# Rebalancing the stretch between the output projection and the MLP's first seven-product multiply: operand differences, unit transposes, early weight rounding and the first hidden sums

A Trainium2 kernel in raw Bass, reviewed for correctness before it was run.

## The reference

~~~python
import jax, jax.numpy as jnp
from jax import lax
import numpy as np
D_MODEL = 1024
BATCH = 1
SEQ = 1024
DEPTH = 1
CHUNK = 64
LEFT_CHUNKS = 8
BAND = LEFT_CHUNKS + 1
CONV_WIDTH = D_MODEL // 2
CONV_GROUP = 64
CONV_GROUPS = CONV_WIDTH // CONV_GROUP
CONV_K = 3
HEAD_DIM = 64
N_HEADS = (D_MODEL - CONV_WIDTH) // HEAD_DIM
ATTN_WIDTH = N_HEADS * HEAD_DIM
MIX_WIDTH = CONV_WIDTH + ATTN_WIDTH
IN_COLS = 3 * CONV_WIDTH + 3 * ATTN_WIDTH
REL_CLIP = 128
REL_TABLE = (CHUNK - 1) + REL_CLIP + 1
D_FF = 4 * D_MODEL
EPS = 1e-6
NEG_INF = -1e30
kernel_name = "hybrid_conv_chunkattn_block"
def rms_norm(x, g):
    xf = x.astype(jnp.float32)
    y = xf * lax.rsqrt(jnp.mean(xf * xf, axis=-1, keepdims=True) + EPS)
    return (y * g.astype(jnp.float32)).astype(x.dtype)
def group_rms_norm(y, g, group):
    shp = y.shape
    yf = y.astype(jnp.float32).reshape(shp[:-1] + (shp[-1] // group, group))
    yf = yf * lax.rsqrt(jnp.mean(yf * yf, axis=-1, keepdims=True) + EPS)
    return (yf.reshape(shp) * g.astype(jnp.float32)).astype(y.dtype)
def short_gated_conv(b, c, h, w_conv, b_conv):
    u = c * h
    y = lax.conv_general_dilated(
        u, w_conv[:, None, :].astype(u.dtype),
        window_strides=(1,), padding=[(CONV_K - 1, 0)],
        dimension_numbers=("NWC", "WIO", "NWC"),
        feature_group_count=CONV_WIDTH)
    return b * (y + b_conv)
def chunk_band_attention(q, k, v, q_gain, k_gain, rel_bias):
    bsz, s, _ = q.shape
    n = s // CHUNK
    q = q.reshape(bsz, n, CHUNK, N_HEADS, HEAD_DIM)
    k = k.reshape(bsz, n, CHUNK, N_HEADS, HEAD_DIM)
    v = v.reshape(bsz, n, CHUNK, N_HEADS, HEAD_DIM)
    q = rms_norm(q, q_gain)
    k = rms_norm(k, k_gain)
    pad = ((0, 0), (LEFT_CHUNKS, 0), (0, 0), (0, 0), (0, 0))
    kp = jnp.pad(k, pad)
    vp = jnp.pad(v, pad)
    k_band = jnp.concatenate([kp[:, o:o + n] for o in range(BAND)], axis=2)
    v_band = jnp.concatenate([vp[:, o:o + n] for o in range(BAND)], axis=2)
    scores = jnp.einsum("bnqhd,bnkhd->bnhqk", q, k_band).astype(jnp.float32)
    scores = scores * (HEAD_DIM ** -0.5)
    q_idx = jnp.arange(CHUNK)[:, None] + LEFT_CHUNKS * CHUNK
    k_idx = jnp.arange(BAND * CHUNK)[None, :]
    dist = jnp.clip(q_idx - k_idx, -(CHUNK - 1), REL_CLIP) + (CHUNK - 1)
    bias = rel_bias[:, dist].astype(jnp.float32)
    scores = scores + bias[None, None]
    key_chunk = (jnp.arange(n)[:, None] - LEFT_CHUNKS
                 + (jnp.arange(BAND * CHUNK) // CHUNK)[None, :])
    valid = key_chunk >= 0
    scores = jnp.where(valid[None, :, None, None, :], scores, NEG_INF)
    p = jax.nn.softmax(scores, axis=-1).astype(v.dtype)
    o = jnp.einsum("bnhqk,bnkhd->bnqhd", p, v_band)
    return o.reshape(bsz, s, ATTN_WIDTH)
def setup_inputs(seed: int = 0) -> dict:
    key = jax.random.key(seed)
    ks = jax.random.split(key, 16)
    f32 = jnp.float32
    nrm = lambda k, shp, sc: jax.random.normal(k, shp, f32) * sc
    gain = lambda k, shp: 1.0 + 0.01 * jax.random.normal(k, shp, f32)
    return {
        "x": jax.random.normal(ks[0], (BATCH, SEQ, D_MODEL), f32),
        "norm_mix_g": gain(ks[1], (DEPTH, D_MODEL)),
        "w_in": nrm(ks[2], (DEPTH, D_MODEL, IN_COLS), D_MODEL ** -0.5),
        "conv_w": nrm(ks[3], (DEPTH, CONV_K, CONV_WIDTH), CONV_K ** -0.5),
        "conv_b": nrm(ks[4], (DEPTH, CONV_WIDTH), 0.01),
        "q_norm_g": gain(ks[5], (DEPTH, HEAD_DIM)),
        "k_norm_g": gain(ks[6], (DEPTH, HEAD_DIM)),
        "rel_bias": nrm(ks[7], (DEPTH, N_HEADS, REL_TABLE), 0.1),
        "conv_out_g": gain(ks[8], (DEPTH, CONV_WIDTH)),
        "attn_out_g": gain(ks[9], (DEPTH, ATTN_WIDTH)),
        "w_out": nrm(ks[10], (DEPTH, MIX_WIDTH, D_MODEL), MIX_WIDTH ** -0.5),
        "norm_mlp_g": gain(ks[11], (DEPTH, D_MODEL)),
        "w_mlp_in": nrm(ks[12], (DEPTH, D_MODEL, D_FF), D_MODEL ** -0.5),
        "w_mlp_out": nrm(ks[13], (DEPTH, D_FF, D_MODEL), D_FF ** -0.5),
    }
def reference(x, norm_mix_g, w_in, conv_w, conv_b, q_norm_g, k_norm_g, rel_bias,
              conv_out_g, attn_out_g, w_out, norm_mlp_g, w_mlp_in, w_mlp_out):
    c0 = CONV_WIDTH
    a0 = 3 * CONV_WIDTH
    for l in range(DEPTH):
        xn = rms_norm(x, norm_mix_g[l])
        z = jnp.einsum("bsd,dc->bsc", xn, w_in[l])
        gb = z[..., 0:c0]
        gc = z[..., c0:2 * c0]
        hh = z[..., 2 * c0:3 * c0]
        q = z[..., a0:a0 + ATTN_WIDTH]
        k = z[..., a0 + ATTN_WIDTH:a0 + 2 * ATTN_WIDTH]
        v = z[..., a0 + 2 * ATTN_WIDTH:a0 + 3 * ATTN_WIDTH]
        y_conv = short_gated_conv(gb, gc, hh, conv_w[l], conv_b[l])
        y_attn = chunk_band_attention(q, k, v, q_norm_g[l], k_norm_g[l], rel_bias[l])
        y_mix = jnp.concatenate(
            [group_rms_norm(y_conv, conv_out_g[l], CONV_GROUP),
             group_rms_norm(y_attn, attn_out_g[l], HEAD_DIM)], axis=-1)
        x = x + jnp.einsum("bsc,cd->bsd", y_mix, w_out[l])
        xn = rms_norm(x, norm_mlp_g[l])
        hid = jnp.square(jax.nn.relu(jnp.einsum("bsd,df->bsf", xn, w_mlp_in[l])))
        x = x + jnp.einsum("bsf,fd->bsd", hid, w_mlp_out[l])
    return x
_drawn_inputs = setup_inputs
def setup_inputs(seed=0):
    import zlib
    import numpy as np
    out = dict(_drawn_inputs(seed))
    spreads = {}
    factors = {'norm_mix_g': 3.826,
     'conv_b': 64.0,
     'q_norm_g': 8.0,
     'k_norm_g': 8.0,
     'conv_out_g': 58.037,
     'attn_out_g': 56.689,
     'norm_mlp_g': 36.648,
     'rel_bias': 5.814}
    for name, (base, spread) in spreads.items():
        noise = np.random.default_rng([zlib.crc32(name.encode()), seed]).standard_normal(out[name].shape)
        drawn = base * np.exp(spread * noise) if base else spread * noise
        out[name] = __import__('jax').numpy.asarray(drawn.astype(out[name].dtype))
    for name, factor in factors.items():
        out[name] = (out[name] * factor).astype(out[name].dtype)
    return out
~~~

## The kernel before

This version passed the check below.

Parts that the change does not touch are left out, as marked.

~~~python
import concourse.bass as bass
from concourse import mybir
from contextlib import ExitStack
F32 = mybir.dt.float32
F32R = mybir.dt.float32r
ALU = mybir.AluOpType
ACT = mybir.ActivationFunctionType
AX = mybir.AxisListType
P = 128
SEQ = 1024
DM = 1024
FF = 4 * DM
CHUNK = 64
LEFT = 8
CW = DM // 2
HD = 64
NHEAD = CW // HD
NTAB = 192
CLIP = 128
EPS = 1e-6
NEG = -1e30
NT = SEQ // P
KD = DM // P
HALF = 512
NH2 = SEQ // HALF
NPAIR = CW // P
PAIR = P // HD
MAXB = LEFT * CHUNK // P + 1
BANDW = MAXB * P
UNITS = NT * PAIR
NF = FF // (2 * P)
PROD = ("P1", "P2", "P3", "P4", "P5", "P6", "P7")
# ... lines 33 to 38 left out
NBLK = 4
NDUO = NBLK * len(W2_ORDER) * 2
RING = 4
HRING = 3
REVW = BANDW + P - 1
VARY = BANDW - 2 * P
SKEW = REVW - VARY
PASSES = ((0, 0), (0, 1), (1, 0))
HI, LO = 0, 1
CBASE = {"q": 3 * CW, "k": 4 * CW, "v": 5 * CW, "C": CW, "H": 2 * CW, "B": 0}
ORDER = ("q", "k", "v", "C", "H", "B")
NW = len(ORDER)
NSLOT = 3
def build(nc, x, norm_mix_g, w_in, conv_w, conv_b, q_norm_g, k_norm_g, rel_bias,
          conv_out_g, attn_out_g, w_out, norm_mlp_g, w_mlp_in, w_mlp_out, out):
    ctx = ExitStack()
    with ctx:
        BASE = 16512
        KB = 1024
        RA, RB, RC, RD, RE = (BASE + KB * o for o in (0, 64, 96, 128, 192))
# ... lines 59 to 110 left out
        WO_EARLY = NSLOT
        kT = put("kT", [P, 2, SEQ], F32R)
        V = put("V", [P, NT, PAIR, 2, HD], F32R)
# ... lines 114 to 152 left out
        PJ = ctx.enter_context(nc.psum_tensor("PJ", [P, 2, HALF], F32))
        SC = ctx.enter_context(nc.psum_tensor("SC", [P, 2 * HALF], F32))
        PT = ctx.enter_context(nc.psum_tensor("PT", [P, 2 * HALF], F32))
        OS = ctx.enter_context(nc.psum_tensor("OS", [P, 2 * HALF], F32))
        OB, SS = OS[:, 0:HALF], OS[:, HALF:2 * HALF]
        UP, UQ = OB[:, 0:2 * P].rearrange("p (b c) -> p b c", b=2), OB[:, 2 * P:4 * P]
        PJF = PJ[:, :, :].rearrange("p a c -> p (a c)")
        revd = nc.dram_tensor("revd", [NHEAD, REVW], F32, kind="Internal").ap()
        skewd = nc.dram_tensor("skewd", [NHEAD, P, SKEW], F32, kind="Internal").ap()
        hsave = nc.dram_tensor("hsave", [SEQ, DM], F32, kind="Internal").ap().rearrange("(t p) d -> p t d", p=P)
        hidd = nc.dram_tensor("hidd", [7, NF, P, HALF], F32, kind="Internal").ap()
# ... lines 164 to 179 left out
        s = {n: ctx.enter_context(nc.semaphore(n)) for n in names}
        PRIMED = 3
# ... lines 182 to 184 left out
        x_in = [ctx.enter_context(nc.semaphore(f"x_in{i}")) for i in range(NT)]
        raw_in = [ctx.enter_context(nc.semaphore(f"raw_in{i}")) for i in range(2)]
        wor_in = [ctx.enter_context(nc.semaphore(f"wor_in{i}")) for i in range(KD)]
        xr_in = [ctx.enter_context(nc.semaphore(f"xr_in{i}")) for i in range(NT)]
        w1_in = [ctx.enter_context(nc.semaphore(f"w1_in{i}")) for i in range(2)]
        hr_in = [ctx.enter_context(nc.semaphore(f"hr_in{i}")) for i in range(HRING)]
        sp_out = {k: ctx.enter_context(nc.semaphore(f"sp_{k}"))
# ... lines 192 to 198 left out
        N_B = NPAIR * NW
        POOL_WO = (0, 1, 2, 3, 5)
        VEC_WO = (4, 6, 7)
        G = 2 * NW
        FIRST, SECOND = slice(HALF, SEQ), slice(0, HALF)
# ... lines 204 to 224 left out
        BANKS = [(OB, PJ[:, 0], PJ[:, 1]), (SS, SC[:, 0:HALF], SC[:, HALF:SEQ])]
        BANK_OF = {"P1": 0, "P2": 0, "P6": 1, "P5": 1, "P3": 1, "P7": 2, "P4": 2}
        def duo(n):
            half_, k = ((FIRST, 0), (FIRST, 4), (SECOND, 4), (SECOND, 0))[n % RING]
            return [[ring[:, a, k + 2 * b:k + 2 * b + 2, half_] for b in range(2)] for a in range(2)]
        HID_OF = {"P1": "h11", "P6": "s2", "P2": "h21", "P5": "s1", "P7": "s3", "P3": "s4", "P4": "h22"}
        HIDD = {k: i for i, k in enumerate(("h11", "h21", "h22", "s1", "s2", "s3", "s4"))}
        W2_SRC = {"P1": b11, "P6": t2, "P2": b21, "P5": b11, "P7": b12, "P3": b22, "P4": b21}
        TS_FOR = {"P6": (0, 2), "P5": None, "P7": (4, 5), "P4": (6, 7)}
        SETS = [(PT[:, :], OS[:, :]), (PJF, SC[:, :])]
        ACC_OF = {"P2": 0, "P3": 1, "P4": 2, "P7": 3, "P1": 4, "P6": 5, "P5": 6}
        UNITS_T = ([("x", t) for t in range(4)] + [("b", 4), ("b", 5), ("b", 6), ("u", 4), ("v", 4), ("u", 5), ("b", 7),
                    ("v", 5), ("u", 6), ("v", 6), ("u", 7), ("v", 7)])
        NPROD2 = NBLK * len(W2_ORDER)
        def unit_bank(n):
            return (PT, SC)[n % 2]
        def unit_out(n, hl):
            kind, t = UNITS_T[n]
            if kind == "x":
                return actT[:, hl, :, col(t)]
            if kind == "b":
                return actT[:, hl, 4:8, col(t)]
            a = 0 if kind == "u" else 2
            return xt[:, a:a + 2, hl, :, (t - 4) * P:(t - 3) * P]
        def unit_in(n):
            kind, t = UNITS_T[n]
            if kind == "x":
                return unit_bank(n)[:, :].rearrange("p (k c) -> p k c", c=P)
            if kind == "b":
                return unit_bank(n)[:, 0:HALF].rearrange("p (k c) -> p k c", c=P)
            return unit_bank(n)[:, :].rearrange("p (a k c) -> p a k c", a=2, c=P)
        def where(n):
            q = n // 2
            return q // 7, W2_ORDER[q % 7], n % 2
        block = ctx.enter_context(nc.Block())
        @block.sync
        def _(sp):
            def load_in(it, w, more=0):
                cols = bass.ds(it * P + (CBASE[ORDER[w]] + more * P), P)
                sp.dma_start(raw_k[:, w % 2], w_in_t[:, :, cols]).then_inc(raw_in[w % 2], 16)
            for t in range(NT):
                sp.dma_start(xin[:, t, :], x_t[:, t, :]).then_inc(x_in[t], 16)
                if t == 0:
                    sp.dma_start(gB[:, :], bass.AP(norm_mix_g.tensor, 0, [[0, P], [1, DM]])).then_inc(s["g_in"], 16)
                if t in (1, 3):
                    load_in(0, t // 2)
# ... lines 271 to 295 left out
            for t in range(NT):
# ... lines 297 to 302 left out
                sp.dma_start(h[:, t, :], x_t[:, t, :]).then_inc(xr_in[t], 16)
            sp.dma_start(gB[:, :], bass.AP(norm_mlp_g.tensor, 0, [[0, P], [1, DM]])).then_inc(s["g_again"], 16)
            for t in range(NT):
                sp.wait_ge(s["hadd_done"], 2 * t + 2)
                sp.dma_start(hsave[:, t, :], h[:, t, :]).then_inc(s["h_outA" if t < 4 else "h_outB" if t < 6 else "h_outC"], 16)
                if t == 5:
                    sp.wait_ge(s["xs_done"], NT + 6)
                    sp.wait_ge(s["h_outB"], 32)
                    load_w1(1)
            def spill(key, i, tile, sem, value, out_sem=None):
                sp.wait_ge(s[sem], value)
                sp.dma_start(hidd[HIDD[key], i], tile).then_inc(sp_out[out_sem or key], 16)
# ... lines 315 to 336 left out
            def spill_last(i):
                spill("h21", i, h21[:, :], "h21_done", i + 1)
                spill("s4", i, hs[:, 3], "hs_done", 4 * i + 4)
            sp.wait_ge(s["tr_done"], NT + len(UNITS_T))
            load_w2(b11, 0, 0, 0, "b11_in")
            for i in range(NF):
# ... lines 343 to 354 left out
                if i == NF - 1:
                    sp.wait_ge(s["q1_done"], W1_AT[("P2", i)] + 1)
                    load_w2(b22, 0, 1, 1, "b22_in")
                    sp.wait_ge(s["w1lo_done"], W1_AT[("P3", i)] + 1)
                    load_w2(b12, 0, 0, 1, "b12_in")
                    sp.wait_ge(s["w1lo_done"], W1_AT[("P4", i)] + 1)
# ... lines 361 to 365 left out
            spill("h22", NF - 1, h22[:, :], "h22_done", NF)
            sp.wait_ge(s["q1_done"], W1_AT[("P5", NF - 1)] + 1)
            load_acc(0)
            load_hid(5)
# ... lines 370 to 392 left out
        def _(pool):
            nc.gpsimd.memset(ident[:, :], 0.0).then_inc(s["consts"], 1)
            pool.wait_ge(s["consts"], 1)
            nc.gpsimd.affine_select(out=ident[:, :], in_=ident[:, :], compare_op=ALU.not_equal, fill=1.0, base=0,
                                    pattern=[[-1, P]], channel_multiplier=1).then_inc(s["consts"], 1)
            with pool.Fori(0, NPAIR) as it:
                for w in range(NW):
                    sl = w % NSLOT
                    pool.wait_ge(raw_in[w % 2], it * (NW // 2 * 16) + 16 * (w // 2 + 1))
                    wait_alone(pool, s["proj_done"], it * G + (PRIMED + (w + 1 if w >= NSLOT else w - 2)))
                    nc.gpsimd.tensor_copy(wsl[:, sl, HI], raw_k[:, w % 2]).then_inc(s["whi_done"], 1)
                    pool.wait_ge(s["whi_done"], it * NW + (w + 1))
                    nc.gpsimd.tensor_tensor(wsl[:, sl, LO], raw_k[:, w % 2], wsl[:, sl, HI].bitcast(F32),
                                            ALU.subtract).then_inc(s["w_ready"], 1)
                    if w == 2:
                        pool.wait_ge(s["sqh_done"], it * 6 + 2)
                        nc.gpsimd.tensor_tensor(sql[:, 1], sq[:, 1], sqh[:, 1].bitcast(F32), ALU.subtract
                                                ).then_inc(s["sqlk_done"], 1)
                        pool.wait_ge(s["hi_done"], it * 4 + 1)
                        nc.gpsimd.tensor_tensor(qT[:, LO, half(0)], zs[:, 0], qT[:, HI, half(0)].bitcast(F32),
                                                ALU.subtract).then_inc(s["qlo_done"], 1)
            for k in POOL_WO:
                pool.wait_ge(s["wohi_done"], k + 1)
                nc.gpsimd.tensor_tensor(wo[:, k, LO, :].rearrange("p (a c) -> p a c", a=2), woraw[:, 2 * k:2 * k + 2, 0:HALF],
                                        wo[:, k, HI, :].rearrange("p (a c) -> p a c", a=2).bitcast(F32), ALU.subtract
                                        ).then_inc(s["woq_ready"], 1)
            def w1_sum(i, j):
# ... lines 420 to 423 left out
                if j == 0:
                    pool.wait_ge(w1_in[i % 2], 16 * (i // 2 + 1))
                if j in (1, 3):
                    pool.wait_ge(s["st_done"], 4 * i + (1 if j == 1 else 2))
                if i:
                    pool.wait_ge(s["w1lo_done"], W1_AT[(("P5", "P6", "P7", "P3")[j], i - 1)] + 1)
                    if j == 1:
                        pool.wait_ge(s["st_done"], 4 * i)
                nc.gpsimd.tensor_tensor(wsum[:, j], x0, x1, op).then_inc(s["st_done"], 1)
            def w1_lo(n):
                name, i = W1_ORDER[n]
                pool.wait_ge(s["w1hi_done"], n + 1)
                nc.gpsimd.tensor_tensor(w1_slot(name, LO), w1_operand(name, i), w1_slot(name, HI).bitcast(F32), ALU.subtract
                                        ).then_inc(s["w1lo_done"], 1)
            for n, (name, i) in enumerate(W1_ORDER):
                if (name, i) == ("P6", 0):
                    pool.wait_ge(s["xs_done"], 2 * NT)
                    pool.wait_ge(s["h_outC"], 32)
                if name == "P6":
                    w1_sum(i, 0)
                    w1_sum(i, 1)
                if name == "P7":
                    w1_sum(i, 2)
                w1_lo(n)
                if name == "P5":
                    w1_sum(i, 3)
            def w2_sum(b, j, d):
                c = slice(2 * d, 2 * d + 2)
                if j == 0:
                    pool.wait_ge(s["b12_in"], 16 * (b + 1))
                    nc.gpsimd.tensor_tensor(b11[:, c], b12[:, c], b11[:, c], ALU.subtract).then_inc(s["ts_done"], 1)
                if j == 1:
                    if b == 0 and d == 0:
                        pool.wait_ge(s["q1_done"], W1_AT[("P7", NF - 1)] + 1)
                    pool.wait_ge(s["b22_in"], 16 * (b + 1))
                    pool.wait_ge(s["ts_done"], 8 * b + 2 * d + 1)
                    nc.gpsimd.tensor_tensor(t2[:, c], b22[:, c], b11[:, c], ALU.subtract).then_inc(s["ts_done"], 1)
                if j == 2:
                    nc.gpsimd.tensor_tensor(b12[:, c], b22[:, c], b12[:, c], ALU.subtract).then_inc(s["ts_done"], 1)
                if j == 3:
                    nc.gpsimd.tensor_tensor(b21[:, c], b21[:, c], t2[:, c], ALU.subtract).then_inc(s["ts_done"], 1)
            for n in range(NDUO):
                b, name, d = where(n)
# ... lines 467 to 471 left out
                if name == "P3":
                    w2_sum(b, 3, d)
                pool.wait_ge(s["wh2_done"], n + 1)
                nc.gpsimd.tensor_tensor(duo(n)[1][LO], W2_SRC[name][:, 2 * d:2 * d + 2], duo(n)[1][HI].bitcast(F32),
                                        ALU.subtract).then_inc(s["wl2_done"], 1)
        GROUPS = (("q", 0), ("k", 0), ("v", 0), ("q", 1), ("k", 1), ("v", 1),
                  ("C", 0), ("H", 0), ("B", 0), ("C", 1), ("H", 1), ("B", 1))
        QKGROUP = (0, 1, 3, 4)
        TURN = (-1, 0, 2, 3, 4, 6)
        OTURN = (5, 9)
        LAST_OTURN = 7
        NLEAD = 4
        REST = (G - NLEAD) * 3 * KD
        FILL = (14,) * 8 + (15,) * 8
        FILL_LAST = (14,) * 12 + (12, 12, 0, 0)
# ... lines 487 to 493 left out
        def _(act):
# ... lines 495 to 498 left out
            def x_stats(t):
# ... lines 500 to 504 left out
                act.activation(sdx[:, t:t + 1], ssx[:, t:t + 1], ACT.Sqrt, bias=eps[:, 0:1],
                               scale=1.0 / DM).then_inc(s["sdx_done"], 1)
            def x_hi(t):
                act.wait_ge(s["tr_done"], t + 1)
                act.activation(actT[:, HI, :, t * P:(t + 1) * P],
                               (SC, PT)[t % 2][:, :].rearrange("p (k c) -> p k c", c=P), ACT.Copy).then_inc(s["xhi_done"], 1)
# ... lines 511 to 547 left out
            def exps(it, u):
                L = P * keys(u)
# ... lines 550 to 552 left out
            def pt_hi(it, u):
                L = P * keys(u)
# ... lines 555 to 574 left out
            def ym_hi(t):
                act.activation(actT[:, HI, :, col(t)], ymix[:, t], ACT.Copy).then_inc(s["ymhi_done"], 1)
            def wo_hi(k):
                act.wait_ge(wor_in[k], 16)
# ... lines 579 to 667 left out
            iteration(NPAIR - 1, True)
            def unit_hi(n):
                act.wait_ge(s["tr_done"], NT + n + 1)
                if UNITS_T[n] == ("u", 4):
                    act.wait_ge(s["wlast_done"], 1)
                act.activation(unit_out(n, HI), unit_in(n), ACT.Copy).then_inc(s["xhi_done"], 1)
            def w1_hi(n):
                name, i = W1_ORDER[n]
                if name in ("P1", "P2", "P4"):
                    act.wait_ge(w1_in[i % 2], 16 * (i // 2 + 1))
                else:
                    act.wait_ge(s["st_done"], 4 * i + {"P5": 1, "P6": 2, "P7": 3, "P3": 4}[name])
                if i:
                    act.wait_ge(s["q1_done"], W1_AT[(name, i - 1)] + 1)
                elif name in ("P5", "P3", "P4"):
                    act.wait_ge(s["wlast_done"], 1)
                else:
                    act.wait_ge(s["h_outA"], 64)
                    act.wait_ge(s["xs_done"], NT + 4)
                act.activation(w1_slot(name, HI), w1_operand(name, i), ACT.Copy).then_inc(s["w1hi_done"], 1)
            def p1_copy(i):
                act.wait_ge(s["q1_done"], W1_AT[("P1", i)] + 1)
                if i >= 2:
                    act.wait_ge(s["c12_done"], i - 1)
                act.activation(p1s(i), BANKS[i % 2][0], ACT.Copy).then_inc(s["p1s_done"], 1)
            for t in range(NT):
                if t == NT - 1:
                    p1_copy(0)
                act.wait_ge(s["hadd_done"], 2 * t + 2)
                act.wait_ge(s["ym_ready"], t + 1)
                act.activation(ymix[:, t].rearrange("p k c -> p (k c)"), h[:, t, :], ACT.Square,
                               accum_out=ssx[:, t:t + 1]).then_inc(s["ssx_done"], 1)
                act.wait_ge(s["ssx_done"], NT + t + 1)
                act.activation(sdx[:, t:t + 1], ssx[:, t:t + 1], ACT.Sqrt, bias=eps[:, 0:1],
                               scale=1.0 / DM).then_inc(s["sdx_done"], 1)
                if t + 4 < NT:
                    ym_hi(t + 4)
                if t >= 1:
                    unit_hi(t - 1)
                if t in (5, 6):
                    w1_hi(t - 5)
            for n, k in ((7, 2), (8, 3), (9, None), (10, None), (11, 4), (12, None), (13, 5), (14, None), (15, 6)):
                unit_hi(n)
                if n == 9:
                    p1_copy(1)
                if k is not None:
                    w1_hi(k)
            def squared(tile, at, rsem, ssem, count):
                act.activation(tile, tile, ACT.Relu).then_inc(s[rsem], 1)
                act.wait_ge(s[rsem], count)
                act.activation(tile, tile, ACT.Square).then_inc(s[ssem], 1)
            def sq11(i):
                act.wait_ge(s["q1_done"], W1_AT[("P2", i)] + 1)
                if i == 0:
                    act.wait_ge(s["tr_done"], NT + len(UNITS_T))
                if i >= 2:
                    act.wait_ge(s["hs_done"], 4 * (i - 2) + 3)
                    act.wait_ge(sp_out[f"h11_{i % 2}"], 16 * (i // 2))
                act.activation(h11[:, i % 2], BANKS[i % 2][0], ACT.Relu).then_inc(s["r11_done"], 1)
# ... lines 727 to 734 left out
            def duo_hi(n):
                b, name, d = where(n)
                if n < RING:
                    act.wait_ge(s["q1_done"], W1_AT[(("P1", "P2", "P3", "P4")[n], NF - 1)] + 1)
                    if n == 3:
                        act.wait_ge(s["c12_done"], NF)
# ... lines 741 to 744 left out
                if name in ("P1", "P2", "P3"):
                    act.wait_ge(s[{"P1": "b11_in", "P2": "b21_in", "P3": "b22_in"}[name]], 16 * (b + 1))
                else:
                    act.wait_ge(s["ts_done"], 8 * b + {"P6": 2 * d + 2, "P5": 2 * d + 1, "P7": 5 + d, "P4": 7 + d}[name])
                act.activation(duo(n)[1][HI], W2_SRC[name][:, 2 * d:2 * d + 2], ACT.Copy).then_inc(s["wh2_done"], 1)
            NQ = len(W1_ORDER)
            for g in range(1, NQ + 1):
# ... lines 752 to 758 left out
                if g < NQ:
                    act.wait_ge(s["q1_done"], g + 1)
                if name in ("P5", "P3", "P4") and g >= 4:
                    sq_other({"P5": "c22", "P3": "c12", "P4": "c21"}[name], i)
# ... lines 763 to 769 left out
        def _(dve):
# ... lines 771 to 784 left out
            def x_scale(t):
# ... lines 786 to 788 left out
                vec.scalar_tensor_tensor(xin[:, t, :], xin[:, t, :], rsx[:, t:t + 1], gB[:, :],
                                         ALU.mult, ALU.mult).then_inc(s["xs_done"], 1)
            def lo_part(t, cols, banks=(SC, PT)):
                vec.tensor_tensor(actT[:, LO, :, cols], banks[t % 2][:, :].rearrange("p (k c) -> p k c", c=P),
                                  actT[:, HI, :, cols].bitcast(F32), ALU.subtract).then_inc(s["xlo_done"], 1)
            dve.wait_ge(s["g_in"], 16)
            for t in range(NT):
# ... lines 796 to 799 left out
            def squares_lo(it, n):
                dve.wait_ge(s["sqh_done"], it * 6 + (n + 1))
                vec.tensor_tensor(sql[:, n % 2], sq[:, zbuf(n)], sqh[:, n % 2].bitcast(F32), ALU.subtract
                                  ).then_inc(s["sql_done"], 1)
            def inverse(it, n, part=None, extra=0):
                b = zbuf(n)
                c = slice(0, HALF) if part is None else slice(part * (HALF // 2), (part + 1) * (HALF // 2))
# ... lines 807 to 815 left out
            def qk_lo(it, n):
                dst = (qT, kT)[n % 2]
                dve.wait_ge(s["hi_done"], it * 4 + (n + 1))
                vec.tensor_tensor(dst[:, LO, half(n // 2)], zs[:, n % 2], dst[:, HI, half(n // 2)].bitcast(F32),
                                  ALU.subtract).then_inc(s["qklo_done"], 1)
            def conv_gate(it, n):
                g = 7 + 3 * n
# ... lines 823 to 861 left out
            def scores(it, u):
                L = P * keys(u)
# ... lines 864 to 868 left out
            def pt_lo(it, u):
                L = P * keys(u)
# ... lines 871 to 1020 left out
            dve.wait_ge(s["prm_in"], 16 * 10)
            vec.tensor_scalar(gqk[:, 0:1], gqk[:, 0:1], HD ** -0.5, None, ALU.mult).then_inc(s["prm_g"], 1)
            dve.wait_ge(s["prm_g"], 1)
            inverse(0, 0, 0, extra=1)
# ... lines 1025 to 1028 left out
            v_lo(0, 0)
            qk_lo(0, 1)
            with dve.Fori(0, NPAIR - 1) as it:
                iteration(it, False)
            iteration(NPAIR - 1, True)
            def unit_lo(n):
                dve.wait_ge(s["xhi_done"], NT + n + 1)
                vec.tensor_tensor(unit_out(n, LO), unit_in(n), unit_out(n, HI).bitcast(F32), ALU.subtract
                                  ).then_inc(s["xlo_done"], 1)
            def parts(t):
                x = ymix[:, t].rearrange("p k c -> p (k c)")
                return x[:, 0:HALF], x[:, HALF:DM]
            def t13(q):
                (xa, xb), (ya, yb) = parts(q), parts(4 + q)
                dve.wait_ge(s["xs_done"], NT + 5 + q)
                dve.wait_ge(s["tr_done"], NT + q + 1)
                vec.tensor_tensor(xa, ya, xa, ALU.subtract).then_inc(s["tt_done"], 1)
                dve.wait_ge(s["tt_done"], 4 * q + 1)
                vec.tensor_tensor(ya, yb, ya, ALU.subtract).then_inc(s["tt_done"], 1)
            def t24(q):
                (xa, xb), (ya, yb) = parts(q), parts(4 + q)
                dve.wait_ge(s["tr_done"], NT + UNITS_T.index(("b", 4 + q)) + 1)
                dve.wait_ge(s["tt_done"], 4 * q + 2)
                vec.tensor_tensor(yb, yb, xa, ALU.subtract).then_inc(s["tt_done"], 1)
                dve.wait_ge(s["tt_done"], 4 * q + 3)
                vec.tensor_tensor(xb, xb, yb, ALU.subtract).then_inc(s["tt_done"], 1)
            for t in range(NT):
                dve.wait_ge(xr_in[t], 16)
                for a in range(2):
                    if t == NT - 1 and a == 1:
                        dve.wait_ge(s["wlast_done"], 1)
                    else:
                        dve.wait_ge(s["proj_done"], PRIMED + G * NPAIR + 2 * t + a + 1)
                    vec.tensor_tensor(h[:, t, half(a)], SC[:, half(a)] if t == 1 else PJ[:, a], h[:, t, half(a)], ALU.add).then_inc(s["hadd_done"], 1)
                if t + 4 < NT:
                    ym_lo(t + 4)
                if t == 0:
                    dve.wait_ge(s["g_again"], 16)
                dve.wait_ge(s["sdx_done"], NT + t + 1)
                vec.reciprocal(rsx[:, t:t + 1], sdx[:, t:t + 1]).then_inc(s["rsx_done"], 1)
                dve.wait_ge(s["rsx_done"], NT + t + 1)
                vec.scalar_tensor_tensor(ymix[:, t].rearrange("p k c -> p (k c)"), h[:, t, :], rsx[:, t:t + 1], gB[:, :],
                                         ALU.mult, ALU.mult).then_inc(s["xs_done"], 1)
                if t < 4 and t >= 1:
                    unit_lo(t - 1)
                if t >= 4:
                    unit_lo(t - 1)
                    if t >= 5:
                        t24(t - 5)
                    t13(t - 4)
            for n in range(7, len(UNITS_T)):
                unit_lo(n)
                if n == 10:
                    t24(3)
            def post(g):
                name, i = W1_ORDER[g]
                a, b, c = BANKS[i % 2]
                if name in ("P6", "P5", "P3", "P4"):
                    dve.wait_ge(s["q1_done"], g + 1)
                if name == "P6":
                    dve.wait_ge(s["p1s_done"], i + 1)
                    vec.tensor_tensor(u2[:, i % 2], b, p1s(i), ALU.add).then_inc(s["u2_done"], 1)
                if name == "P5":
                    vec.tensor_tensor(u4[:, :], b, p1s(i), ALU.add).then_inc(s["u4_done"], 1)
                    dve.wait_ge(s["u4_done"], i + 1)
                    if i:
                        dve.wait_ge(sp_out["h22"], 16 * i)
                    vec.tensor_tensor(h22[:, :], c, u4[:, :], ALU.add).then_inc(s["c22_done"], 1)
                if name == "P3":
                    vec.tensor_tensor(h12[:, :], b, p1s(i), ALU.add).then_inc(s["c12_done"], 1)
                if name == "P4":
                    if i:
                        dve.wait_ge(sp_out["h21"], 16 * i)
                    vec.tensor_tensor(h21[:, :], c, u2[:, i % 2], ALU.add).then_inc(s["c21_done"], 1)
            def hid_sums(i):
                dve.wait_ge(s["h12_done"], i + 1)
                dve.wait_ge(s["h22_done"], i + 1)
                dve.wait_ge(s["h11_done"], i + 1)
                for j, (x0, x1, op) in enumerate(((h12[:, :], h22[:, :], ALU.add), (hs[:, 0], h11[:, i % 2], ALU.subtract),
                                                  (h11[:, i % 2], h12[:, :], ALU.subtract))):
                    if j == 1:
                        dve.wait_ge(s["hs_done"], 4 * i + 1)
                    if i:
                        dve.wait_ge(sp_out[f"s{j + 1}"], 16 * i)
                    vec.tensor_tensor(hs[:, j], x0, x1, op).then_inc(s["hs_done"], 1)
            def hid_sum4(i):
                dve.wait_ge(s["h21_done"], i + 1)
                dve.wait_ge(s["hs_done"], 4 * i + 2)
                if i:
                    dve.wait_ge(sp_out["s4"], 16 * i)
                vec.tensor_tensor(hs[:, 3], h21[:, :], hs[:, 1], ALU.subtract).then_inc(s["hs_done"], 1)
            def duo_lo(n):
                dve.wait_ge(s["hh2_done"], n + 1)
# ... lines 1122 to 1135 left out
                    else:
                        vec.tensor_tensor(dst, src, dst, ALU.add).then_inc(s["dr_done"], 1)
            def fold(j, k, before):
                if before:
                    dve.wait_ge(s["fin_done"], before)
                vec.tensor_tensor(acc[:, j], acc[:, j], acc[:, k], ALU.add).then_inc(s["fin_done"], 1)
            NQ = len(W1_ORDER)
            for g in range(NQ):
                post(g)
                if g >= 10 and W1_ORDER[g - 2][0] == "P3":
                    hid_sums(W1_ORDER[g - 2][1])
                if g >= 11 and W1_ORDER[g - 1][0] == "P4":
                    hid_sum4(W1_ORDER[g - 1][1])
                if g in (NQ - 5, NQ - 4):
                    duo_lo(g - (NQ - 5))
            duo_lo(2)
            duo_lo(3)
            hid_sums(NF - 1)
            hid_sum4(NF - 1)
# ... lines 1155 to 1175 left out
        def _(pe):
# ... lines 1177 to 1179 left out
            def x_transpose(t):
                pe.wait_ge(s["xs_done"], t + 1)
                if t >= 2:
                    pe.wait_ge(s["xlo_done"], t - 1)
                bank = (SC, PT)[t % 2]
                for k in range(KD):
                    last = nc.tensor.transpose(bank[:, k * P:(k + 1) * P], xin[:, t, k * P:(k + 1) * P], ident[:, :])
                last.then_inc(s["tr_done"], 1)
            def group_product(it, g, r, first=False, cols=slice(0, HALF)):
                kind, hf = GROUPS[g]
# ... lines 1190 to 1207 left out
            def sum_squares(it, n, extra=0):
                if n == 1:
                    pe.wait_ge(s["sqlk_done"], it + 1)
                else:
                    pe.wait_ge(s["sql_done"], it * 5 + (0, None, 1, 2, 3, 4)[n] + 1)
                pe.wait_ge(s["ss_read"], it * 8 + (TURN[n] + 2 + extra))
                mm(SS[:, :], ones[:, :], sqh[:, n % 2], start=True, stop=False)
# ... lines 1215 to 1270 left out
            def w_out_both(k, tiles=(0, 1)):
                for t in tiles:
                    if k == 0:
                        pe.wait_ge(s["ym_ready"], t + 1)
                    if t == 0:
                        mine, sem = (POOL_WO, "woq_ready") if k in POOL_WO else (VEC_WO, "wo_ready")
                        pe.wait_ge(s[sem], mine.index(k) + 1)
                    for hf in range(2):
                        w_out_products(t, hf, k)
# ... lines 1280 to 1383 left out
            iteration(NPAIR - 1, True)
            def unit_transpose(n):
                kind, t = UNITS_T[n]
                bank = unit_bank(n)
                if n >= 2:
                    pe.wait_ge(s["xlo_done"], NT + n - 1)
                if kind == "x" or kind == "b":
                    pe.wait_ge(s["xs_done"], NT + t + 1)
                    src = [ymix[:, t, k, :] for k in range(0 if kind == "x" else 4, KD)]
                else:
                    pe.wait_ge(s["tt_done"], 4 * (t - 4) + 4)
                    first, second = ((t - 4, 0), (t, 4)) if kind == "u" else ((t, 0), (t - 4, 4))
                    src = [ymix[:, a, c + k, :] for a, c in (first, second) for k in range(4)]
                for j, x_ in enumerate(src):
                    last = nc.tensor.transpose(bank[:, j * P:(j + 1) * P], x_, ident[:, :])
                last.then_inc(s["tr_done"], 1)
            def product(n):
                name, i = W1_ORDER[n]
                out_ = BANKS[i % 2][BANK_OF[name]]
                pe.wait_ge(s["w1lo_done"], n + 1)
                if name == "P1":
                    if i == 0:
                        pe.wait_ge(s["xlo_done"], NT + 4)
                        pe.wait_ge(s["oq_done"], NPAIR * UNITS // 2)
                    elif i == 1:
                        pe.wait_ge(s["ss_read"], NPAIR * 8 + 2)
# ... lines 1410 to 1413 left out
                if name == "P6":
                    if i < 2:
                        pe.wait_ge(s["xlo_done"], NT + len(UNITS_T))
                        pe.wait_ge(s["hadd_done"], 2 * NT)
                    else:
                        pe.wait_ge(s["c12_done"], i - 1)
                if name == "P7" and i >= 2:
                    pe.wait_ge(s["c21_done"], i - 1)
                if name in ("P5", "P3", "P4"):
                    pe.wait_ge(s[{"P5": "u2_done", "P3": "u4_done", "P4": "c22_done"}[name]], i + 1)
                for r in range(12):
                    k, (a, b) = r // 3, PASSES[r % 3]
                    last = mm(out_, w1_slot(name, a)[:, k], moving(name, b, k), start=(r == 0 and name in ("P1", "P6", "P7")),
                              stop=(r == 11), skip_group_check=True)
                last.then_inc(s["q1_done"], 1)
            for t in range(2, NT):
                pe.wait_ge(s["ym_ready"], t + 1)
                for hf in range(2):
                    pe.wait_ge(s["hadd_done"], 2 * t - 1 + hf if t > 2 else 1 + hf)
                    for k in range(KD):
                        w_out_products(t, hf, k)
                    if t == 2 and hf == 0:
                        unit_transpose(0)
                    if t == NT - 1 and hf == 0:
                        product(0)
                unit_transpose(t - 1)
            def duo_products(n, tiles=range(4)):
                q, d = n // 2, n % 2
                name = W2_ORDER[q % 7]
                hid_, w_ = duo(n)
                pe.wait_ge(s["hl2_done"], n + 1)
                pe.wait_ge(s["wl2_done"], n + 1)
                if d == 0:
                    if q == 0:
                        pe.wait_ge(s["r11_done"], NF)
# ... lines 1449 to 1452 left out
                        pe.wait_ge(s["dr_done"], 2 * (q - 1))
                for p in tiles:
                    out_ = SETS[q % 2][p // 2][:, half(p % 2)]
                    for r in range(6):
                        j, (a, b) = r // 3, PASSES[r % 3]
                        last = mm(out_, hid_[a][:, j, p * P:(p + 1) * P], w_[b][:, j, :],
                                  start=(r == 0 and d == 0 and name in ("P1", "P6", "P7")), stop=(r == 5 and d == 1),
                                  skip_group_check=True)
                return last
            for n, units in ((1, (7, 8)), (2, (9, 10, 11)), (3, (12, 13, 14, 15))):
                product(n)
                for u in units:
                    unit_transpose(u)
            for n in range(4, len(W1_ORDER) - 2):
                product(n)
            duo_products(0).then_inc(s["d2_done"], 1)
            product(len(W1_ORDER) - 2)
            product(len(W1_ORDER) - 1)
            for n in range(1, NDUO - 2):
                duo_products(n).then_inc(s["d2_done"], 1)
            for p in range(4):
                duo_products(NDUO - 2, (p,))
                duo_products(NDUO - 1, (p,)).then_inc(s["d2_done"], 1)
_INS = ["x", "norm_mix_g", "w_in", "conv_w", "conv_b", "q_norm_g", "k_norm_g", "rel_bias",
        "conv_out_g", "attn_out_g", "w_out", "norm_mlp_g", "w_mlp_in", "w_mlp_out"]
def kernel(**inputs):
# ... lines 1479 to 1483 left out
    for name in _INS:
        a = np.ascontiguousarray(inputs[name])
        arrays[f"in_{name}"] = a
        args.append(nc.dram_tensor(f"in_{name}", a.shape, mybir.dt.from_np(a.dtype), kind="ExternalInput").ap())
    args.append(nc.dram_tensor("out_0", (1, SEQ, DM), F32, kind="ExternalOutput").ap())
# ... lines 1489 to 1492 left out
~~~

## The change

The change shortens the handover from the output projection to the MLP. Pool takes over the token-block differences for the first three tile pairs, and the Vector engine keeps only the last pair. The transpose of unit 6 and the rounding of the third weight operand move up into the last projection tile, and the early products are split in halves with unit transposes between them, so that PE, ACT and the Vector engine wait less on each other. The first hidden sums now run just after `u4` of the second column block, with an explicit wait that protects `h12`.

~~~diff
--- before.py
+++ after.py
@@ -232,10 +232,10 @@
         W2_SRC = {"P1": b11, "P6": t2, "P2": b21, "P5": b11, "P7": b12, "P3": b22, "P4": b21}
         TS_FOR = {"P6": (0, 2), "P5": None, "P7": (4, 5), "P4": (6, 7)}
         SETS = [(PT[:, :], OS[:, :]), (PJF, SC[:, :])]
         ACC_OF = {"P2": 0, "P3": 1, "P4": 2, "P7": 3, "P1": 4, "P6": 5, "P5": 6}
-        UNITS_T = ([("x", t) for t in range(4)] + [("b", 4), ("b", 5), ("b", 6), ("u", 4), ("v", 4), ("u", 5), ("b", 7),
-                    ("v", 5), ("u", 6), ("v", 6), ("u", 7), ("v", 7)])
+        UNITS_T = ([("x", t) for t in range(4)] + [("b", 4), ("b", 5), ("b", 6), ("u", 4), ("v", 4), ("u", 5), ("v", 5),
+                    ("b", 7), ("u", 6), ("v", 6), ("u", 7), ("v", 7)])
         NPROD2 = NBLK * len(W2_ORDER)
         def unit_bank(n):
             return (PT, SC)[n % 2]
         def unit_out(n, hl):
@@ -252,8 +252,11 @@
                 return unit_bank(n)[:, :].rearrange("p (k c) -> p k c", c=P)
             if kind == "b":
                 return unit_bank(n)[:, 0:HALF].rearrange("p (k c) -> p k c", c=P)
             return unit_bank(n)[:, :].rearrange("p (a k c) -> p a k c", a=2, c=P)
+        def parts(t):
+            x = ymix[:, t].rearrange("p k c -> p (k c)")
+            return x[:, 0:HALF], x[:, HALF:DM]
         def where(n):
             q = n // 2
             return q // 7, W2_ORDER[q % 7], n % 2
         block = ctx.enter_context(nc.Block())
@@ -434,9 +437,23 @@
                 name, i = W1_ORDER[n]
                 pool.wait_ge(s["w1hi_done"], n + 1)
                 nc.gpsimd.tensor_tensor(w1_slot(name, LO), w1_operand(name, i), w1_slot(name, HI).bitcast(F32), ALU.subtract
                                         ).then_inc(s["w1lo_done"], 1)
+            def t1234(q):
+                (xa, xb), (ya, yb) = parts(q), parts(4 + q)
+                pool.wait_ge(s["xs_done"], NT + 5 + q)
+                pool.wait_ge(s["tr_done"], NT + q + 1)
+                nc.gpsimd.tensor_tensor(xa, ya, xa, ALU.subtract).then_inc(s["tt_done"], 1)
+                pool.wait_ge(s["tt_done"], 4 * q + 1)
+                nc.gpsimd.tensor_tensor(ya, yb, ya, ALU.subtract).then_inc(s["tt_done"], 1)
+                pool.wait_ge(s["tr_done"], NT + UNITS_T.index(("b", 4 + q)) + 1)
+                pool.wait_ge(s["tt_done"], 4 * q + 2)
+                nc.gpsimd.tensor_tensor(yb, yb, xa, ALU.subtract).then_inc(s["tt_done"], 1)
+                pool.wait_ge(s["tt_done"], 4 * q + 3)
+                nc.gpsimd.tensor_tensor(xb, xb, yb, ALU.subtract).then_inc(s["tt_done"], 1)
             for n, (name, i) in enumerate(W1_ORDER):
+                if n < 3:
+                    t1234(n)
                 if (name, i) == ("P6", 0):
                     pool.wait_ge(s["xs_done"], 2 * NT)
                     pool.wait_ge(s["h_outC"], 32)
                 if name == "P6":
@@ -692,8 +709,10 @@
                 act.activation(p1s(i), BANKS[i % 2][0], ACT.Copy).then_inc(s["p1s_done"], 1)
             for t in range(NT):
                 if t == NT - 1:
                     p1_copy(0)
+                    w1_hi(2)
+                    unit_hi(6)
                 act.wait_ge(s["hadd_done"], 2 * t + 2)
                 act.wait_ge(s["ym_ready"], t + 1)
                 act.activation(ymix[:, t].rearrange("p k c -> p (k c)"), h[:, t, :], ACT.Square,
                                accum_out=ssx[:, t:t + 1]).then_inc(s["ssx_done"], 1)
@@ -701,15 +720,15 @@
                 act.activation(sdx[:, t:t + 1], ssx[:, t:t + 1], ACT.Sqrt, bias=eps[:, 0:1],
                                scale=1.0 / DM).then_inc(s["sdx_done"], 1)
                 if t + 4 < NT:
                     ym_hi(t + 4)
-                if t >= 1:
+                if 1 <= t < NT - 1:
                     unit_hi(t - 1)
                 if t in (5, 6):
                     w1_hi(t - 5)
-            for n, k in ((7, 2), (8, 3), (9, None), (10, None), (11, 4), (12, None), (13, 5), (14, None), (15, 6)):
+            for n, k in ((7, None), (8, 3), (9, None), (10, None), (11, 4), (12, None), (13, 5), (14, None), (15, 6)):
                 unit_hi(n)
-                if n == 9:
+                if n == 10:
                     p1_copy(1)
                 if k is not None:
                     w1_hi(k)
             def squared(tile, at, rsem, ssem, count):
@@ -1034,15 +1053,13 @@
             def unit_lo(n):
                 dve.wait_ge(s["xhi_done"], NT + n + 1)
                 vec.tensor_tensor(unit_out(n, LO), unit_in(n), unit_out(n, HI).bitcast(F32), ALU.subtract
                                   ).then_inc(s["xlo_done"], 1)
-            def parts(t):
-                x = ymix[:, t].rearrange("p k c -> p (k c)")
-                return x[:, 0:HALF], x[:, HALF:DM]
             def t13(q):
                 (xa, xb), (ya, yb) = parts(q), parts(4 + q)
                 dve.wait_ge(s["xs_done"], NT + 5 + q)
                 dve.wait_ge(s["tr_done"], NT + q + 1)
+                dve.wait_ge(s["tt_done"], 4 * q)
                 vec.tensor_tensor(xa, ya, xa, ALU.subtract).then_inc(s["tt_done"], 1)
                 dve.wait_ge(s["tt_done"], 4 * q + 1)
                 vec.tensor_tensor(ya, yb, ya, ALU.subtract).then_inc(s["tt_done"], 1)
             def t24(q):
@@ -1055,8 +1072,9 @@
             for t in range(NT):
                 dve.wait_ge(xr_in[t], 16)
                 for a in range(2):
                     if t == NT - 1 and a == 1:
+                        unit_lo(6)
                         dve.wait_ge(s["wlast_done"], 1)
                     else:
                         dve.wait_ge(s["proj_done"], PRIMED + G * NPAIR + 2 * t + a + 1)
                     vec.tensor_tensor(h[:, t, half(a)], SC[:, half(a)] if t == 1 else PJ[:, a], h[:, t, half(a)], ALU.add).then_inc(s["hadd_done"], 1)
@@ -1070,16 +1088,14 @@
                 vec.scalar_tensor_tensor(ymix[:, t].rearrange("p k c -> p (k c)"), h[:, t, :], rsx[:, t:t + 1], gB[:, :],
                                          ALU.mult, ALU.mult).then_inc(s["xs_done"], 1)
                 if t < 4 and t >= 1:
                     unit_lo(t - 1)
-                if t >= 4:
+                if 4 <= t < NT - 1:
                     unit_lo(t - 1)
-                    if t >= 5:
-                        t24(t - 5)
-                    t13(t - 4)
+            t13(3)
             for n in range(7, len(UNITS_T)):
                 unit_lo(n)
-                if n == 10:
+                if UNITS_T[n] == ("b", 7):
                     t24(3)
             def post(g):
                 name, i = W1_ORDER[g]
                 a, b, c = BANKS[i % 2]
@@ -1089,13 +1105,17 @@
                     dve.wait_ge(s["p1s_done"], i + 1)
                     vec.tensor_tensor(u2[:, i % 2], b, p1s(i), ALU.add).then_inc(s["u2_done"], 1)
                 if name == "P5":
                     vec.tensor_tensor(u4[:, :], b, p1s(i), ALU.add).then_inc(s["u4_done"], 1)
+                    if i == 1:
+                        hid_sums(0)
                     dve.wait_ge(s["u4_done"], i + 1)
                     if i:
                         dve.wait_ge(sp_out["h22"], 16 * i)
                     vec.tensor_tensor(h22[:, :], c, u4[:, :], ALU.add).then_inc(s["c22_done"], 1)
                 if name == "P3":
+                    if i:
+                        dve.wait_ge(s["hs_done"], 4 * i - 1)
                     vec.tensor_tensor(h12[:, :], b, p1s(i), ALU.add).then_inc(s["c12_done"], 1)
                 if name == "P4":
                     if i:
                         dve.wait_ge(sp_out["h21"], 16 * i)
@@ -1141,9 +1161,9 @@
                 vec.tensor_tensor(acc[:, j], acc[:, j], acc[:, k], ALU.add).then_inc(s["fin_done"], 1)
             NQ = len(W1_ORDER)
             for g in range(NQ):
                 post(g)
-                if g >= 10 and W1_ORDER[g - 2][0] == "P3":
+                if g >= 12 and W1_ORDER[g - 2][0] == "P3":
                     hid_sums(W1_ORDER[g - 2][1])
                 if g >= 11 and W1_ORDER[g - 1][0] == "P4":
                     hid_sum4(W1_ORDER[g - 1][1])
                 if g in (NQ - 5, NQ - 4):
@@ -1396,9 +1416,9 @@
                     src = [ymix[:, a, c + k, :] for a, c in (first, second) for k in range(4)]
                 for j, x_ in enumerate(src):
                     last = nc.tensor.transpose(bank[:, j * P:(j + 1) * P], x_, ident[:, :])
                 last.then_inc(s["tr_done"], 1)
-            def product(n):
+            def product(n, rows=range(12)):
                 name, i = W1_ORDER[n]
                 out_ = BANKS[i % 2][BANK_OF[name]]
                 pe.wait_ge(s["w1lo_done"], n + 1)
                 if name == "P1":
@@ -1420,13 +1440,14 @@
                 if name == "P7" and i >= 2:
                     pe.wait_ge(s["c21_done"], i - 1)
                 if name in ("P5", "P3", "P4"):
                     pe.wait_ge(s[{"P5": "u2_done", "P3": "u4_done", "P4": "c22_done"}[name]], i + 1)
-                for r in range(12):
+                for r in rows:
                     k, (a, b) = r // 3, PASSES[r % 3]
                     last = mm(out_, w1_slot(name, a)[:, k], moving(name, b, k), start=(r == 0 and name in ("P1", "P6", "P7")),
                               stop=(r == 11), skip_group_check=True)
-                last.then_inc(s["q1_done"], 1)
+                if rows.stop == 12:
+                    last.then_inc(s["q1_done"], 1)
             for t in range(2, NT):
                 pe.wait_ge(s["ym_ready"], t + 1)
                 for hf in range(2):
                     pe.wait_ge(s["hadd_done"], 2 * t - 1 + hf if t > 2 else 1 + hf)
@@ -1435,9 +1456,11 @@
                     if t == 2 and hf == 0:
                         unit_transpose(0)
                     if t == NT - 1 and hf == 0:
                         product(0)
-                unit_transpose(t - 1)
+                        unit_transpose(6)
+                if t < NT - 1:
+                    unit_transpose(t - 1)
             def duo_products(n, tiles=range(4)):
                 q, d = n // 2, n % 2
                 name = W2_ORDER[q % 7]
                 hid_, w_ = duo(n)
@@ -1458,12 +1481,15 @@
                         last = mm(out_, hid_[a][:, j, p * P:(p + 1) * P], w_[b][:, j, :],
                                   start=(r == 0 and d == 0 and name in ("P1", "P6", "P7")), stop=(r == 5 and d == 1),
                                   skip_group_check=True)
                 return last
-            for n, units in ((1, (7, 8)), (2, (9, 10, 11)), (3, (12, 13, 14, 15))):
-                product(n)
-                for u in units:
-                    unit_transpose(u)
+            for n, u in ((1, 7), (2, 9), (3, 11)):
+                unit_transpose(u)
+                product(n, range(6))
+                unit_transpose(u + 1)
+                product(n, range(6, 12))
+            for u in (13, 14, 15):
+                unit_transpose(u)
             for n in range(4, len(W1_ORDER) - 2):
                 product(n)
             duo_products(0).then_inc(s["d2_done"], 1)
             product(len(W1_ORDER) - 2)
~~~

## The check

The check is the build for the chip, then a run in the instruction-level simulator with its race detector on. The run must end, and the outputs must be finite and agree with the reference within bounds. The ways it can end:

A. it passes
B. a data race: two accesses to the same memory (SBUF, PSUM or DRAM) that nothing orders, a PSUM bank conflict among them
C. a semaphore race: a wait that different increments can meet, or an increment or clear that is not ordered with a wait and can change what the wait sees
D. deadlock or hang: instructions wait on each other for ever, whether the build finds the cycle, the simulator stops, or the run times out
E. NaN or inf turns up in an output or on the way
F. wrong values: finite, but they differ from the reference by more than the check allows
G. a read of memory that was never written or still holds another tile's data, or an access out of bounds
H. the build refuses the kernel: no space, an operand or instruction that the hardware rules do not allow, or a check of the builder such as low-precision accumulation
I. the chip stops the program with an error

## The review, before the run

`W1_ORDER` is not shown. The Pool self-waits in `w1_sum` and the two-slot `u2` suggest P1,P2 (i=0), P1,P2 (i=1), then P6_0 P7_0 P5_0 P6_1 P3_0 P7_1 P4_0 P5_1. The old guards `g >= 10` and `g >= 11` fit this, with P3_0 at 8, P4_0 at 10 and P5_1 at 11.

**`tt_done`, now from two engines.** Pool makes increments 1..12 in `t1234(0..2)` and waits for at most 11. The Vector engine waits `dve.wait_ge(s["tt_done"], 4 * q)`, which is 12, before adding 13..16. PE waits for 4, 8, 12 and 16, so no value can be met by the wrong increment.

**`ymix` under Pool.** Tile 4+q is written at `xs_done` NT+5+q, and `t1234` waits for that. `xa` and `xb` are overwritten after x unit q (`tr_done` NT+q+1). `yb` is overwritten after its b unit (NT+5, NT+6, NT+7). Each dependent step waits on the previous count. In-place subtraction already occurs in `w2_sum`.

**Cycle through Pool.** `w1_lo(0)` now sits behind unit 4, `w1_lo(1)` behind unit 5 and `w1_lo(2)` behind unit 6. PE issues unit 4 at t=5 and unit 5 at t=6. Unit 6 follows `product(0)`, which needs only `w1lo_done` 1. There is no cycle.

**Last projection tile.**
- ACT waits `q1_done` 1, then `w1_in[1]`, then `tr_done` NT+7. `load_w1(1)` needs only `xs_done` NT+6 and `h_outB`, both reachable before t=7 finishes.
- DVE runs `unit_lo(6)` before the last add, and PE's (7,1) projection needs only `hadd_done` 14.
- Unit 6 overwrites `actT` at `col(6)`, whose projection reads precede the transpose on PE.
- The early `w1_hi(2)`, P1 with i=1, reuses its slot only after `q1_done` 1.

**Units and PSUM.** Units 0..15 are each issued once, in the same order on PE, ACT and DVE. The wait `xlo_done >= NT+n-1` releases the PT or SC pair from unit n-2. Unit 10 (v5) uses PT and unit 11 (b7) uses the first half of SC, matching `unit_in`. `t24(3)` follows `unit_lo(11)`. It supplies 16 before unit 14, and units 12 and 13 need only 12.

**Split products.** Only r=0 starts a group. Only the half with `rows.stop == 12` increments `q1_done`. The transposes in between use PT and SC, while products 1..3 use the OB and SS banks, so no `has_written` bit of an open sum is cleared; the Trainium skill's PSUM page limits that clear to the bank written. `p1_copy(1)` needs product 2, which ends after unit 10. ACT reaches the copy after `unit_hi(10)`, before product 3 needs it.

**Hidden sums, the least trustworthy place.**
- Moving `hid_sums(0)` into P5 of i=1 is safe only if that post comes no later than `hid_sum4(0)`, which waits `hs_done` 2 on the same queue. With P5_1 at 11 the post runs first, then `hid_sum4(0)` at the same g. Had P5_1 come later, DVE would block itself.
- The ACT results it waits for belong to products 1, 6 and 8 and need nothing from `u4` of i=1.
- `h22` is overwritten only after the `hs_done` 1 wait inside `hid_sums`, so its old reader has finished.
- `h12` loses its indirect ordering through `u4_done`. The new wait 4i-1 equals 4(i-1)+3, the third sum of the previous block, and restores it.
- `h11` is still guarded by `hs_done` 4(i-2)+3.
- `g >= 12` drops only the old call for block 0. The next P3 comes later, and the final block is still handled after the loop.

**Build and numerics.** `parts` moves to the shared scope after `ymix` exists. Pool touches SBUF only. The arithmetic is the same fp32 subtraction, and no buffer is newly read before it is written.

Chances: A 87%, B 4%, C 1%, D 5%, E 0.5%, F 1.5%, G 0.5%, H 0.5%, I 0%.

Forecast: A

## The result

The version passed the check. It also gave the right result on a Trainium2 chip.

## An earlier try

An earlier version of this change failed with a data race:

~~~text
RaceCondition: Single-core race (core 0)
READ(h22_57) without proper synchronization with prior op WRITE(h22_57) which is DVE instruction #600, but this READ is only synchronized with DVE instructions through #599.
Prior Instruction I-3922 : DVE TensorTensor wait:S[sp_h22]>=16 out=[dt.float32@h22_57_set:[[512, 128], [1, 512]]] in=[dt.float32@SC_set+512:[[1024, 128], [1, 512]], dt.float32@u4_53_set:[[512, 128], [1, 512]]] op=AluOpType.add  update:S[c22_done]++1
Current Instruction I-3926 : DVE TensorTensor wait:S[h11_done]>=1 out=[dt.float32@hs_58_set:[[2048, 128], [1, 512]]] in=[dt.float32@h12_55_set:[[512, 128], [1, 512]], dt.float32@h22_57_set:[[512, 128], [1, 512]]] op=AluOpType.add  update:S[hs_done]++1
~~~

From that version to this one:

~~~diff
--- before.py
+++ after.py
@@ -1100,23 +1100,27 @@
                 name, i = W1_ORDER[g]
                 a, b, c = BANKS[i % 2]
                 if name in ("P6", "P5", "P3", "P4"):
                     dve.wait_ge(s["q1_done"], g + 1)
                 if name == "P6":
                     dve.wait_ge(s["p1s_done"], i + 1)
                     vec.tensor_tensor(u2[:, i % 2], b, p1s(i), ALU.add).then_inc(s["u2_done"], 1)
                 if name == "P5":
                     vec.tensor_tensor(u4[:, :], b, p1s(i), ALU.add).then_inc(s["u4_done"], 1)
+                    if i == 1:
+                        hid_sums(0)
                     dve.wait_ge(s["u4_done"], i + 1)
                     if i:
                         dve.wait_ge(sp_out["h22"], 16 * i)
                     vec.tensor_tensor(h22[:, :], c, u4[:, :], ALU.add).then_inc(s["c22_done"], 1)
                 if name == "P3":
+                    if i:
+                        dve.wait_ge(s["hs_done"], 4 * i - 1)
                     vec.tensor_tensor(h12[:, :], b, p1s(i), ALU.add).then_inc(s["c12_done"], 1)
                 if name == "P4":
                     if i:
                         dve.wait_ge(sp_out["h21"], 16 * i)
                     vec.tensor_tensor(h21[:, :], c, u2[:, i % 2], ALU.add).then_inc(s["c21_done"], 1)
             def hid_sums(i):
                 dve.wait_ge(s["h12_done"], i + 1)
                 dve.wait_ge(s["h22_done"], i + 1)
                 dve.wait_ge(s["h11_done"], i + 1)
@@ -1154,20 +1158,18 @@
             def fold(j, k, before):
                 if before:
                     dve.wait_ge(s["fin_done"], before)
                 vec.tensor_tensor(acc[:, j], acc[:, j], acc[:, k], ALU.add).then_inc(s["fin_done"], 1)
             NQ = len(W1_ORDER)
             for g in range(NQ):
                 post(g)
                 if g >= 12 and W1_ORDER[g - 2][0] == "P3":
                     hid_sums(W1_ORDER[g - 2][1])
-                if W1_ORDER[g] == ("P5", 1):
-                    hid_sums(0)
                 if g >= 11 and W1_ORDER[g - 1][0] == "P4":
                     hid_sum4(W1_ORDER[g - 1][1])
                 if g in (NQ - 5, NQ - 4):
                     duo_lo(g - (NQ - 5))
             duo_lo(2)
             duo_lo(3)
             hid_sums(NF - 1)
             hid_sum4(NF - 1)
             for q in range(NPROD2 - 1):
~~~

## Which parts matter

Each of these was run through the same check:

- the change without its part at lines 1038 to 1059 (from `def parts(t):`) of the kernel before: failed with a semaphore race ("SemaphoreRace: DVE (I-3875) increments semaphore 180:tt_done from 12 to 13 and is not ordered after Pool (I-845)'s wait for it >= 5, which can be met by Pool (I-843) (incremented it to 5) and also by this update: on hardware the wait may pass after either.")
- the change without its part at lines 1428 to 1465 (from `last.then_inc(s["q1_done"], 1)`) of the kernel before: passed the check

## Why

**`tt_done` with two producers.** Pool makes increments 1 to 12 in `t1234(0..2)`, and the Vector engine makes 13 to 16 for the last pair. The Vector engine's first increment is held by `dve.wait_ge(s["tt_done"], 4 * q)`, which is 12 for q = 3. Pool's highest wait is `4 * q + 3` = 11, and it comes before the twelfth increment in Pool's code. At 12, therefore, every Pool wait on this semaphore has passed.

The run without the hunk from `def parts(t):` decides this place. The Vector engine's step "from 12 to 13" was not ordered after Pool's wait "for it >= 5", which is `4 * q + 1` for q = 1. PE's arrival at the last tile does not supply that order, because the `w1lo_done` wait of `product(0)` is for 1, and Pool issues that increment before `t1234(1)`. The same left-out range also held the new `unit_lo(6)` call. The message names only `tt_done`, so what the missing call would have done is not shown.

**`h22` and `hid_sums(0)`.** The earlier try called `hid_sums(0)` after `post(g)` of `("P5", 1)`. By then the Vector engine had issued the write of `h22` that waits `sp_h22` >= 16, which is `16 * i` with i = 1. The read is from `hid_sums(0)`, since it waits `h11_done` >= 1. The detector reported that nothing orders this read after that write, although both sit on one queue. The order was also wrong in meaning: block 0's sum came after block 1's raw sum had replaced its operand. A wait on `c22_done` would order the pair and still read the wrong block (not run).

The passing version calls `hid_sums(0)` between the `u4` add and the `h22` add. Inside it, `dve.wait_ge(s["hs_done"], 4 * i + 1)` before the second sum shows that the first sum, the one that reads `h22`, has finished.

**`h12`.** The third sum reads `h12`, and the next block's P3 overwrites it. The wait `4 * i - 1` equals `4 * (i - 1) + 3`, the count after the third sum of the previous block. Leaving out this wait alone was not run. The earlier try lacked it too, but stopped first on `h22`.

**Pool's place in the chain.** `t1234(2)` waits for unit 6. On PE, `unit_transpose(6)` stands after `product(0)`, which waits for `w1lo_done` 1. Pool's `w1_lo(0)` stands before `t1234(2)`, so the chain moves. With all three `t1234` calls before the loop, Pool would wait at `t1234(2)` for unit 6 while PE waited at `product(0)` for the later `w1_lo(0)` (not run).

**The last projection tile.** The Vector engine runs `unit_lo(6)` before its final `hadd_done` increment. ACT runs `unit_hi(6)` before `act.wait_ge(s["hadd_done"], 2 * t + 2)`. With those two ACT lines swapped, ACT would wait for an add that stands behind `unit_lo(6)`, which waits for ACT (not run).

**PE's interleaving.** The run without the part from `last.then_inc(s["q1_done"], 1)` passed. That part held the early unit 6, the split products and the `rows.stop == 12` guard together. The other engines' new order therefore passes the check under PE's old order as well, and the interleaving is not needed for the pass. With the split present, the guard keeps one `q1_done` increment per product. A split without the guard was not run.

**Not settled.** `W1_ORDER` and several ACT waits are not printed, so the claim that `hid_sums(0)` always finds its inputs rests on the passing run. No timing is shown.

## On a chip

The version also gave the right result on a Trainium2 chip, but a right result does not show how much time was saved. The Trainium skill's page "GPSIMD Engine Reference" puts a two-input elementwise operation on GPSIMD at about twice the Vector engine's time, with contention for the SBUF interfaces they share, so the gain from moving the differences to Pool is open.

## The review in hindsight

The forecast was right. Two steps decided it. The first is the `tt_done` count: "The Vector engine waits `dve.wait_ge(s["tt_done"], 4 * q)`, which is 12, before adding 13..16." The run without that hunk failed with a semaphore race on exactly this semaphore.

The second is the choice of `hid_sums(0)` as the place of least trust, with the step "`h22` is overwritten only after the `hs_done` 1 wait inside `hid_sums`, so its old reader has finished." The earlier try failed on this buffer when the call stood after the overwrite.

The review worked out the position of the fifth product of block 1 from guards, since the order list is not printed, and said so. Its account of the new `h12` wait fits the code, but no run tests that wait alone. No real flaw shows.

## What to carry to other kernels

When part of a sequence moves to a second engine and both engines increment one semaphore, make the later engine wait for the earlier engine's final count before its first increment; otherwise that increment may meet a wait meant for the first engine. When a reader of a reused buffer moves later in a queue, place it before the next block's overwrite and let a completion wait stand between the two. Program order on one Vector queue did not satisfy the race detector. Here the rest of the change could be checked without the moves within PE's queue, as the passing run without that part shows.
